# A change to a kernel

A Trainium2 kernel in Tile. Each change is traced through the code before it is run; then its result is given, and at the end why.

## The inputs

From the reference program:

~~~python
D_MODEL = 1024
BATCH = 1
SEQ = 1024
DEPTH = 1
EPS = 1e-6
N_BRANCH = 3
BRANCH_WIDTH = D_MODEL // 2
GLA_HEADS = 4
GLA_DV = BRANCH_WIDTH // GLA_HEADS
GLA_DK = GLA_DV // 2
GLA_RANK = 16
GLA_TAU = 16.0
GLA_CHUNK = 16
GLA_QK = GLA_HEADS * GLA_DK
GLA_V = GLA_HEADS * GLA_DV
SC_WIDTH = BRANCH_WIDTH
CONV_K = 3
DIL_PATTERNS = ((128, 1), (512, 4), (2048, 16))
DIL_GROUPS = len(DIL_PATTERNS)
DIL_HEADS = 4
DIL_HD = BRANCH_WIDTH // DIL_HEADS
DIL_W = DIL_GROUPS * DIL_HEADS * DIL_HD
DIL_BLOCK = 128
ROPE_THETA = 10000.0
D_FF = 2816
IN_SIZES = (GLA_QK, GLA_QK, GLA_V, GLA_V, GLA_RANK,
            SC_WIDTH, SC_WIDTH, SC_WIDTH,
            DIL_W, DIL_W, DIL_W)
IN_COLS = sum(IN_SIZES)
kernel_name = "hybrid_gated_gla_shortconv_dilated_attn"
_drawn_inputs = setup_inputs
def setup_inputs(seed: int = 0) -> dict:
    key = jax.random.key(seed)
    ks = jax.random.split(key, 24)
    f32 = jnp.float32
    def nrm(k, shape, scale):
        return jax.random.normal(k, shape, f32) * scale
    def gain(k, shape):
        return 1.0 + 0.02 * jax.random.normal(k, shape, f32)
    x = jax.random.normal(ks[0], (BATCH, SEQ, D_MODEL), f32)
    offset = jax.random.randint(ks[1], (BATCH, 1), 0, 4096, dtype=jnp.int32)
    positions = (offset + jnp.arange(SEQ, dtype=jnp.int32)[None, :]).astype(jnp.int32)
    return {
        "x": x,
        "positions": positions,
        "w_in": nrm(ks[2], (DEPTH, D_MODEL, IN_COLS), D_MODEL ** -0.5),
        "w_alpha_up": nrm(ks[3], (DEPTH, GLA_RANK, GLA_QK), GLA_RANK ** -0.5),
        "b_alpha": nrm(ks[4], (DEPTH, GLA_QK), 0.1),
        "gla_norm_g": gain(ks[5], (DEPTH, GLA_DV)),
        "sc_conv_w": nrm(ks[6], (DEPTH, CONV_K, SC_WIDTH), CONV_K ** -0.5),
        "w_gate": nrm(ks[7], (DEPTH, D_MODEL, N_BRANCH * D_MODEL), D_MODEL ** -0.5),
        "b_gate": nrm(ks[8], (DEPTH, N_BRANCH * D_MODEL), 0.02),
        "w_branch": nrm(ks[9], (DEPTH, N_BRANCH, BRANCH_WIDTH, D_MODEL), BRANCH_WIDTH ** -0.5),
        "w_mix_out": nrm(ks[10], (DEPTH, D_MODEL, D_MODEL), D_MODEL ** -0.5),
        "pre_mix_g": gain(ks[11], (DEPTH, D_MODEL)),
        "post_mix_g": gain(ks[12], (DEPTH, D_MODEL)),
        "pre_ffn_g": gain(ks[13], (DEPTH, D_MODEL)),
        "post_ffn_g": gain(ks[14], (DEPTH, D_MODEL)),
        "w_ff_gate": nrm(ks[15], (DEPTH, D_MODEL, D_FF), D_MODEL ** -0.5),
        "w_ff_up": nrm(ks[16], (DEPTH, D_MODEL, D_FF), D_MODEL ** -0.5),
        "ff_conv_w": nrm(ks[17], (DEPTH, CONV_K, D_FF), CONV_K ** -0.5),
        "ff_conv_b": nrm(ks[18], (DEPTH, D_FF), 0.02),
        "w_ff_down": nrm(ks[19], (DEPTH, D_FF, D_MODEL), D_FF ** -0.5),
    }
def setup_inputs(seed=0):
    import zlib
    import numpy as np
    out = dict(_drawn_inputs(seed))
    spreads = {}
    factors = {'b_alpha': 3.052,
     'gla_norm_g': 5.73,
     'b_gate': 8.0,
     'post_mix_g': 3.507,
     'pre_ffn_g': 3.299,
     'post_ffn_g': 4.964,
     'ff_conv_b': 4.892}
    for name, (base, spread) in spreads.items():
        noise = np.random.default_rng([zlib.crc32(name.encode()), seed]).standard_normal(out[name].shape)
        drawn = base * np.exp(spread * noise) if base else spread * noise
        out[name] = __import__('jax').numpy.asarray(drawn.astype(out[name].dtype))
    for name, factor in factors.items():
        out[name] = (out[name] * factor).astype(out[name].dtype)
    return out
~~~

## The kernel

This version passes the check below. Parts that the changes do not touch are left out, as marked.

~~~python
import math
from contextlib import ExitStack, nullcontext
import numpy as np
import concourse.bass as bass
from concourse import mybir
from concourse._compat import with_exitstack
F32 = mybir.dt.float32
F32R = mybir.dt.float32r
I32 = mybir.dt.int32
U8 = mybir.dt.uint8
AF = mybir.ActivationFunctionType
OP = mybir.AluOpType
T = 1024
D = 1024
FF = 2816
EPS = 1e-6
HD = 128
SCALE = HD ** -0.5
THETA = 10000.0
IN_COLS = 7696
COL_GQ, COL_GK, COL_GV, COL_GO, COL_A = 0, 256, 512, 1024, 1536
COL_SB, COL_SC, COL_SX = 1552, 2064, 2576
COL_DQ, COL_DK, COL_DV = 3088, 4624, 6160
NEG = -1.0e30
K_ID, K_MA, K_M2, K_INV = 0, 128, 384, 512
K_ALL = 513
M_ID, M_LV = 0, 128
M_ALL = 128 + 7 * 64
C_BG, C_SW, C_FW, C_FB, C_BA = 0, 24, 36, 102, 124
C_ALL = 126
# ... lines 31 to 48 left out
def two_pi_parts():
    parts, rest = [], 2.0 * math.pi
    for _ in range(5):
        e = math.floor(math.log2(rest))
        q = 2.0 ** (e - 5)
        v = math.floor(rest / q) * q
        parts.append(v)
        rest -= v
    parts.append(rest)
    return parts
@with_exitstack
def trunk(ctx: ExitStack, tc, x, positions, w_in, w_alpha_up, b_alpha, gla_norm_g, sc_conv_w,
# ... lines 61 to 63 left out
    V, S, G, PE = nc.vector, nc.scalar, nc.gpsimd, nc.tensor
    main = ctx.enter_context(tc.tile_pool(name="main", bufs=1))
    rawp = ctx.enter_context(tc.tile_pool(name="raw", bufs=3))
    wp = ctx.enter_context(tc.tile_pool(name="wp", bufs=2))
    sm = ctx.enter_context(tc.tile_pool(name="sm", bufs=2))
    psum = ctx.enter_context(tc.tile_pool(name="psum", bufs=1, space=bass.MemoryType.PSUM))
    dram = ctx.enter_context(tc.tile_pool(name="dram", bufs=1, space=bass.MemoryType.DRAM))
    def pt(tag, name):
        return psum.tile([128, 512], F32, name=name, tag=tag,
                         bufs={"g": 4, "s": 2, "t": 1, "o": 1}[tag])
    def slot(tag, shape, dt=F32, name=None):
        return main.tile(shape, dt, name=name or tag, tag=tag)
    d_sig = dram.tile([3 * D, T], F32, name="d_sig")
    d_ysc = dram.tile([512, T], F32, name="d_ysc")
    d_qk = dram.tile([2, 1536, T], F32, name="d_qk")
    d_gqk = dram.tile([512, T], F32, name="d_gqk")
    d_go = dram.tile([8, 128, 512], F32, name="d_go")
    d_v = dram.tile([3, T, 512], F32, name="d_v")
    d_x1 = dram.tile([T, D], F32, name="d_x1")
    d_act = dram.tile([FF, T], F32, name="d_act")
    d_st = [dram.tile([48, 128], F32, name=f"d_st{i}") for i in range(4)]
    d_c = [dram.tile([3, T], F32, name=f"d_c{i}") for i in range(4)]
    cst = main.tile([128, K_ALL], F32, name="cst")
# ... lines 87 to 90 left out
    mk = main.tile([128, M_ALL], U8, name="mk")
    identm = mk[:, :128]
    def row_bcast(dst, src, n, off=0):
        nc.sync.dma_start(dst, bass.AP(tensor=src.tensor, offset=src.offset + off, ap=[[0, 128], [1, n]]))
# ... lines 95 to 98 left out
    w_br2 = w_branch.rearrange("l b r c -> (l b r) c")
    w_mix2 = w_mix_out.rearrange("l r c -> (l r) c")
# ... lines 101 to 103 left out
    eps = main.tile([128, 1], F32, name="eps")
    V.memset(eps, EPS)
    S.activation(sm.tile([128, 1], F32, name="rq"), eps, AF.Sqrt)
    def rstd(ss, n, w=1):
        if w == 2:
            s1 = sm.tile([128, 1], F32, name="rs")
            V.tensor_tensor(s1, ss[:, :1], ss[:, 1:], op=OP.add)
            ss, w = s1, 1
        q = sm.tile([128, w], F32, name="rq")
        S.activation(q, ss, AF.Sqrt, bias=eps, scale=1.0 / n)
        v = sm.tile([128, w], F32, name="rv")
        V.tensor_scalar(v, ss, 1.0 / n, EPS, op0=OP.mult, op1=OP.add)
        r0 = sm.tile([128, w], F32, name="rr")
        V.reciprocal(r0, q)
        t = sm.tile([128, w], F32, name="rt")
# ... lines 119 to 124 left out
        r = sm.tile([128, w], F32, name="ro")
        V.tensor_tensor(r, r0, t, op=OP.mult)
        return r
    def split(h, l, src, eng=V):
        S.activation(h, src, AF.Copy)
        eng.tensor_tensor(l, src, h.bitcast(F32), op=OP.subtract)
    class W:
        pass
    def wload(aps, shape):
        raws = []
        for ap in aps:
            raws.append(rawp.tile([128, shape[0] // len(aps), shape[1]], F32, name="raw", tag="raw"))
            nc.sync.dma_start(raws[-1], ap)
        return raws
    def wunit(aps, shape, pool=None, raws=None, eng=V):
        u = W()
        a, n = shape
        if pool is None:
            u.h = wp.tile([128, a, n], F32R, name="wh", tag="wh")
            u.l = wp.tile([128, a, n], F32R, name="wl", tag="wl")
        else:
            u.h, u.l = pool
        step = a // len(aps)
        for i, ap in enumerate(aps):
            raw = raws[i] if raws else wload([ap], [step, n])[0]
            split(u.h[:, i * step:(i + 1) * step], u.l[:, i * step:(i + 1) * step], raw, eng)
        return u
    def cols_of(src, c0, n=256, k=8):
        v = src.rearrange("(k p) c -> p k c", p=128)
        h = k // 2
        return [v[:, :h, c0:c0 + n], v[:, h:k, c0:c0 + n]], [k, n]
    def wcols(src, c0, n=256, k=8):
        return wunit(*cols_of(src, c0, n, k))
    def gemm_row(ps, u, c0, kw, kx, xs, st, en):
        a, b = u.h[:, kw, c0:c0 + 128], u.l[:, kw, c0:c0 + 128]
        for h in range(2):
            PE.matmul(ps[h], a, xs[h][0][:, kx, :], start=st, stop=False)
        for h in range(2):
            PE.matmul(ps[h], a, xs[h][1][:, kx, :], start=False, stop=False)
        for h in range(2):
            PE.matmul(ps[h], b, xs[h][0][:, kx, :], start=False, stop=en)
    def gemm(wl_, c0, ks, xs, name):
        ps = [pt("g", f"{name}{h}") for h in range(2)]
        wh, wl = wl_
        nk = len(ks)
        for i, (kw, kx) in enumerate(ks):
            st, en = i == 0, i == nk - 1
            a = wh[:, kw, c0:c0 + 128]
            b = wl[:, kw, c0:c0 + 128]
            for h in range(2):
                PE.matmul(ps[h], a, xs[h][0][:, kx, :], start=st, stop=False)
            for h in range(2):
                PE.matmul(ps[h], a, xs[h][1][:, kx, :], start=False, stop=False)
            for h in range(2):
                PE.matmul(ps[h], b, xs[h][0][:, kx, :], start=False, stop=en)
        return ps
# ... lines 181 to 213 left out
    def seven(src, c0, B, Ts, tmp, dst, use):
# ... lines 215 to 219 left out
        for i in range(2):
            sets.append([wp.tile([128, 4, 4, 128], F32R, name=n, tag=n) for n in ("wh", "wl")])
# ... lines 222 to 224 left out
        G.tensor_tensor(s1, A21, A22, op=OP.add)
        split(*op(2), s1)
        G.tensor_tensor(s2, s1, A11, op=OP.subtract)
        split(*op(3), s2)
        G.tensor_tensor(s1, A12, s2, op=OP.subtract)
        split(*op(4), s1)
        G.tensor_tensor(A21, A11, A21, op=OP.subtract)
# ... lines 232 to 235 left out
        def prod(ps, a, b, first):
            for k in range(4):
                for n, (x, y) in enumerate(((0, 0), (0, 1), (1, 0))):
                    PE.matmul(ps, a[x][:, k], b[y][:, k], start=first and k == 0 and n == 0,
                              stop=k == 3 and n == 2, skip_group_check=not first)
        X, Y, Z = pt("g", "sX"), pt("s", "sY"), pt("g", "sZ")
# ... lines 242 to 246 left out
        V.tensor_tensor(c11, c11, Y, op=OP.add)
# ... lines 248 to 255 left out
        V.tensor_tensor(c12, c12, Z, op=OP.add)
        prod(X, op(5), tt(2), False)
        V.tensor_tensor(c22, c22, X, op=OP.add)
        use(0, 1, c12)
        use(1, 1, c22)
        def rest():
            prod(X, op(6), tt(3), False)
            use(1, 0, X)
        pending.append(rest)
    pending = []
    def last_product():
        while pending:
            pending.pop(0)()
    class Ring:
        def __init__(self, aps):
            self.aps, self.n = aps, 0
        def __call__(self, *_):
            self.n += 1
            return self.aps[(self.n - 1) % len(self.aps)]
    def halves_ring(tags=("t0", "t1", "t2")):
        ts = [slot(t, [128, 2, 512], name="ring") for t in tags]
        return Ring([t[:, i] for t in ts for i in range(2)])
    H = [[main.tile([128, 8, 512], F32R, name=f"H{h}{c}", tag=f"H{h}{c}") for c in "hl"] for h in range(2)]
    def to_channels(src, t, dst):
        hh, hl = dst[t // 4]
        c0 = (t % 4) * 128
        for q in range(2):
            p = pt("s", "tr")
            for k in range(4):
                PE.transpose(p[:, k * 128:(k + 1) * 128], src[:, (q * 4 + k) * 128:(q * 4 + k + 1) * 128], ident)
            pv = p.rearrange("p (k t) -> p k t", k=4)
            split(hh[:, q * 4:q * 4 + 4, c0:c0 + 128], hl[:, q * 4:q * 4 + 4, c0:c0 + 128], pv)
# ... lines 288 to 302 left out
    for t in range(8):
        xt = xg[t // 4][:, t % 4]
        ss = sm.tile([128, 1], F32, name="ss")
# ... lines 306 to 308 left out
        V.scalar_tensor_tensor(xt2, xt, r, gpre, op0=OP.mult, op1=OP.mult)
# ... lines 310 to 322 left out
    cols = main.tile([128, C_ALL], F32, name="cols")
# ... lines 324 to 326 left out
    ggl = main.tile([128, 128], F32, name="ggl")
    row_bcast(ggl, gla_norm_g, 128)
    wup = main.tile([32, 256], F32, name="wup")
# ... lines 330 to 333 left out
    TS = [slot(f"G{i}", [128, 2, 4, 512], F32R, name=f"T{i}") for i in range(4)]
    STMP = [fr[:, 3, :512], fr[:, 3, 512:]]
    def gate_out(dt):
        def use(i, l, c, to=None):
            d = dt + i
            o = to if to is not None else (ring() if (i, l) == (1, 0) else c)
            S.activation(o, c, AF.Sigmoid, bias=cols[:, C_BG + d:C_BG + d + 1])
            nc.sync.dma_start(d_sig[d * 128:(d + 1) * 128, l * 512:l * 512 + 512], o)
        return use
# ... lines 343 to 347 left out
        hs = lambda l: slice(l * 512, l * 512 + 512)
        def use_c(i, l, c):
            if (i, l) == (1, 0):
                S.activation(cx[1][:, hs(0)], c, AF.Copy)
        def use_x(i, l, c, jp=jp):
            V.tensor_tensor(cx[i][:, hs(l)], cx[i][:, hs(l)], c, op=OP.mult)
            if (i, l) in ((0, 1), (1, 0)):
                j = 2 * jp + i
                w = [cols[:, C_SW + 4 * a + j:C_SW + 4 * a + j + 1] for a in range(3)]
                S.activation(y[i], cx[i], AF.Copy, scale=w[2])
                V.scalar_tensor_tensor(y[i][:, 1:], cx[i][:, :T - 1], w[1], y[i][:, 1:], op0=OP.mult, op1=OP.add)
                V.scalar_tensor_tensor(y[i][:, 2:], cx[i][:, :T - 2], w[0], y[i][:, 2:], op0=OP.mult, op1=OP.add)
        def use_b(i, l, c, jp=jp):
            V.tensor_tensor(y[i][:, hs(l)], y[i][:, hs(l)], c, op=OP.mult)
            r = (2 * jp + i) * 128
            nc.sync.dma_start(d_ysc[r:r + 128, hs(l)], y[i][:, hs(l)])
# ... lines 364 to 368 left out
    pos = rawp.tile([128, T], I32, name="pos", tag="raw")
# ... lines 370 to 372 left out
    MAGIC = 1.5 * 2.0 ** 23
# ... lines 374 to 377 left out
    PI = 3.14159265
    V.tensor_scalar(nn, ang, PI, -2.0 * math.pi, op0=OP.is_gt, op1=OP.mult)
    V.tensor_tensor(ang, ang, nn, op=OP.add)
    V.tensor_scalar(nn, ang, -PI, 2.0 * math.pi, op0=OP.is_lt, op1=OP.mult)
    V.tensor_tensor(ang, ang, nn, op=OP.add)
# ... lines 383 to 391 left out
    DIL = (1, 4, 16)
    SW = Ring([fr[:, 2, :512], fr[:, 2, 512:]])
# ... lines 394 to 412 left out
    def gla_out(w):
        def use(i, l, c):
            o = ring() if (i, l) == (1, 0) else c
            if w == 0 or o is not c:
                S.activation(o, c, AF.Copy, scale=0.125 if w == 0 else 1.0)
            r = (2 * w + i) * 128
            nc.sync.dma_start(d_gqk[r:r + 128, l * 512:l * 512 + 512], o)
        return use
    seven(w_in2, COL_GQ, H, TS, STMP, ring, gla_out(0))
    seven(w_in2, COL_GK, H, TS, STMP, ring, gla_out(1))
    vops = Ring([wp.tile([128, 2, 4, 256], F32R, name=n, tag=n) for n in ("wh", "wl", "wh", "wl")])
    vsrc = [fr[:, i].rearrange("p (k c) -> p k c", k=4) for i in range(4)]
    vsrc = Ring(vsrc + [rawp.tile([128, 4, 256], F32, name="vsrc", tag="raw") for i in range(3)])
    vout = Ring([slot(t, [128, T], name="vout") for t in ("t0", "t1", "t2")])
    def seven_tok(g):
        v = w_in2.rearrange("(k p) c -> p k c", p=128)
        c0 = COL_DV + 512 * g
        A = {}
# ... lines 431 to 435 left out
        def op(src):
            o = vops()
            split(o[:, 0], o[:, 1], src)
            return o
        def add(o, a, b, how=OP.subtract):
            G.tensor_tensor(o, a, b, op=how)
            return o
        blk = lambda j, l: (H[l][0][:, 4 * j:4 * j + 4], H[l][1][:, 4 * j:4 * j + 4])
        tt = lambda i: (TS[i][:, 0], TS[i][:, 1])
        def prod(ps, a, b, first):
            for t in range(4):
                o = ps[t // 2][:, t % 2 * 256:t % 2 * 256 + 256]
                ts = slice(t * 128, t * 128 + 128)
                for k in range(4):
                    for n, (x, y) in enumerate(((0, 0), (1, 0), (0, 1))):
                        PE.matmul(o, b[y][:, k, ts], a[:, x, k], start=first and t % 2 == 0 and k == 0 and n == 0,
                                  stop=k == 3 and n == 2, skip_group_check=not first or t % 2 == 1)
        def copy(c, ps):
            for h in range(2):
                S.activation(c[:, h * 512:h * 512 + 512], ps[h], AF.Copy)
        def plus(c, ps):
            for h in range(2):
                V.tensor_tensor(c[:, h * 512:h * 512 + 512], c[:, h * 512:h * 512 + 512], ps[h], op=OP.add)
        def store(c, i, l):
            nc.sync.dma_start(d_v[g, l * 512:l * 512 + 512, i * 256:i * 256 + 256].rearrange("(t p) e -> p t e", p=128),
                              c.rearrange("p (t e) -> p t e", t=4))
        X = [pt("g", "vX") for h in range(2)]
# ... lines 463 to 466 left out
        Y = [pt("s", "vY") for h in range(2)]
# ... lines 468 to 470 left out
        Z = [pt("g", "vZ") for h in range(2)]
# ... lines 472 to 484 left out
        def rest():
            prod(X, o, tt(3), False)
            c21 = vout()
            copy(c21, X)
            store(c21, 1, 0)
# ... lines 490 to 494 left out
    PQ = slot("G1", [128, 4, T], name="gPQ")
    for j in range(4):
        nc.sync.dma_start(qk[:, j], d_gqk[j * 128:(j + 1) * 128])
    wa_raw = rawp.tile([128, 8, 16], F32, name="wa_raw", tag="raw")
    wa = rawp.tile([128, 8, 32], F32R, name="wa", tag="raw")
# ... lines 500 to 527 left out
    G.memset(PQ[:, 2:4], 0.0)
    gv = slot("G3", [128, 8, 512], name="gv")
    gsg = Ring([t[:, i] for t in (slot("t0", [128, 2, 512], name="sg0"), slot("t1", [128, 2, 512], name="sg1"))
                for i in range(2)])
    def tok_piece(u, name, tp):
        p = pt("g", name).rearrange("p (a c) -> p a c", a=2)
        for a in range(2):
            t = 2 * tp + a
            hh, hl = H[t // 4]
            cs = slice((t % 4) * 128, (t % 4) * 128 + 128)
            for k in range(8):
                PE.matmul(p[:, a], hh[:, k, cs], u.h[:, k], start=k == 0, stop=False)
                PE.matmul(p[:, a], hh[:, k, cs], u.l[:, k], start=False, stop=False)
                PE.matmul(p[:, a], hl[:, k, cs], u.h[:, k], start=False, stop=k == 7)
        return p
    def pieces():
# ... lines 544 to 548 left out
        for n in range(2):
            u = wcols(w_in2, COL_GO + n * 256)
            for tp in (2, 3, 0, 1):
                p = tok_piece(u, "gop", tp)
                sg = gsg()
                S.activation(sg, p.rearrange("p a c -> p (a c)"), AF.Silu)
                s4 = sg.rearrange("p (a e) -> p a e", e=128)
                G.tensor_tensor(s4, s4, ggl[:, None, :].to_broadcast([128, 4, 128]), op=OP.mult)
                nc.sync.dma_start(d_go[n * 4 + tp], sg)
                yield
    Sb = slot("G2", [128, 8, 4, 128], name="Sb")
    G.memset(Sb, 0.0)
    lv = slot("G4", [128, 4, T], name="lv")
    G.memset(lv, 0.0)
    qkf = qk.rearrange("p a t -> p (a t)")
    PQf = PQ.rearrange("p a t -> p (a t)")
    lvf = lv.rearrange("p a t -> p (a t)")
    def gla_diag():
        for bp in range(4):
            for w in range(2):
                bs = slice(w * 64, w * 64 + 64)
                p = pt("s", "gd").rearrange("p (c i) -> p c i", i=128)
                for c in range(4):
                    ts = slice((2 * bp + c // 2) * 128, (2 * bp + c // 2) * 128 + 128)
                    PE.matmul(p[:, c], qk[bs, 2 + c % 2, ts], qk[bs, c % 2, ts], start=True, stop=True)
                V.copy_predicated(Sb[:, 2 * bp:2 * bp + 2].rearrange("p b (a w) i -> p w (b a) i", w=2)[:, w],
                                  identm[:, None, :].to_broadcast([128, 4, 128]), p)
    def gla_level(l):
# ... lines 577 to 599 left out
        for bp in range(4):
            p = pt("s", "gs").rearrange("p (c i) -> p c i", i=128)
            for c in range(4):
                b, a = 2 * bp + c // 2, c % 2
                PE.matmul(p[:, c], ks[:, a, b * 128:b * 128 + 128],
                          lvf[:, (a * 8 + b) * 128:(a * 8 + b) * 128 + 128], start=True, stop=True)
            o = Sb[:, 2 * bp:2 * bp + 2].rearrange("p b h (n w s) -> p (b h) n w s", w=2, s=s)[:, :, :, 1]
            V.copy_predicated(o, m[:, None].to_broadcast([128, 8, 64 // s, s]),
# ... lines 608 to 613 left out
        for _ in range(2 if l else 3):
            next(more, None)
    for _ in more:
        pass
    def again(src, j, hi, lo, eng=V):
        raw = rawp.tile([128, T], F32, name="yr", tag="raw")
        nc.sync.dma_start(raw, src[j * 128:(j + 1) * 128])
        split(hi, lo, raw, eng)
    yh, yl, zh, zl = [main.tile([128, 4, T], F32R, name=f"y{t}", tag=t) for t in ("H0h", "H0l", "H1h", "H1l")]
    for j in range(4):
        again(d_ysc, j, zh[:, j], zl[:, j], G if j < 2 else V)
    b4 = slot("G4", [128, 4, T], name="dE")
    wps = Ring([wp.tile([128, 2, 4, 256], F32R, name=n, tag=n) for n in ("wh", "wl")])
    m01 = [wp.tile([128, 2, T], F32, name="m01", tag=n) for n in ("wh", "wl")]
    m01 = [t[:, i] for t in m01 for i in range(2)] + [b4[:, i] for i in range(4)]
    dec = sm.tile([128, 2, 8], F32, name="dec", bufs=1)
    S.activation(PQ[:, :2], PQ[:, :2], AF.Exp, scale=1.0 / 16.0)
# ... lines 631 to 642 left out
    ssg = sm.tile([128, 32], F32, name="ssg", bufs=1)
    state = None
    states = slot("t2", [128, 2, 2, 128], name="states")
    for b in range(8):
        po = [pt(tag, "go")[:, :256].rearrange("p (a e) -> p a e", a=2) for tag in "ot"]
        for h in range(4):
            bs = slice((h % 2) * 64, (h % 2) * 64 + 64)
            p = po[h % 2][:, h // 2]
            PE.matmul(p, Sb[:, b, h], gv[:, b, h * 128:h * 128 + 128], start=True, stop=b == 0)
            if b:
                PE.matmul(p, qk[bs, h // 2, b * 128:b * 128 + 128], state[bs, h // 2], start=False, stop=True)
        if b < 7:
            p2 = pt("s", "gst")[:, :256].rearrange("p (a e) -> p a e", a=2)
            for h in range(4):
                bs = slice((h % 2) * 64, (h % 2) * 64 + 64)
                PE.matmul(p2[bs, h // 2], kin[:, b, h * 64:h * 64 + 64], gv[:, b, h * 128:h * 128 + 128],
                          start=True, stop=True)
            new = states[:, b % 2]
            for a in range(2):
# ... lines 662 to 673 left out
    for n in range(2):
        for tp in range(4):
            sg = gsg()
            nc.sync.dma_start(sg, d_go[n * 4 + tp])
            y4 = gv[:, 2 * tp:2 * tp + 2, n * 256:n * 256 + 256].rearrange("p b (h e) -> p b h e", h=2)
            r4 = rg.rearrange("p (b h) -> p b h", h=4)[:, 2 * tp:2 * tp + 2, 2 * n:2 * n + 2]
            V.tensor_tensor(y4, y4, r4[:, :, :, None].to_broadcast([128, 2, 2, 128]), op=OP.mult)
            sgv = sg.rearrange("p (a c) -> p a c", a=2)
            G.tensor_tensor(sgv, sgv, gv[:, 2 * tp:2 * tp + 2, n * 256:n * 256 + 256], op=OP.mult)
            pT = pt("s", "yT")
# ... lines 684 to 687 left out
            split(yh[:, 2 * n:2 * n + 2, ts], yl[:, 2 * n:2 * n + 2, ts], pT.rearrange("p (h t) -> p h t", h=2))
    b0 = slot("G0", [128, 4, T], name="dA")
    b1 = slot("G1", [128, 4, T], name="dB")
    b2 = slot("G2", [128, 4, T], name="dC")
    b3 = slot("G3", [128, 4, T], name="dD")
    QK = Ring([b0[:, i] for i in range(4)] + [b1[:, i] for i in range(2)])
    VB = Ring([b2[:, i] for i in range(4)])
    OT = [b3[:, i] for i in range(4)] + [b1[:, i] for i in (2, 3)]
    SP = [slot(t, [128, 2, 512], name="sp") for t in ("t0", "t2")]
    SP = Ring([t[:, i] for t in SP for i in range(2)])
    PTs = slot("t1", [128, 2, 512], name="pts")
    def own(ap, g, h=None):
        return ap if g == 0 else ap.rearrange("p (m r) -> p r m", r=DIL[g])
    ORDER = [(j, g) for j in range(4) for g in (0, 1, 2)]
    qs, ks, vs = [[None] * 12 for _ in range(3)]
    def load_qk(n, w):
        j, g = ORDER[n]
        dst = QK()
        r = (g * 4 + j) * 128
        if g == 2 and w == 0:
            for h in range(2):
                nc.sync.dma_start(dst.rearrange("p (r h m) -> p h r m", h=2, r=16)[:, h],
                                  d_qk[w, r:r + 128, h * 512:h * 512 + 512].rearrange("p (r m) -> p r m", r=16))
        else:
            nc.sync.dma_start(dst, d_qk[w, r:r + 128])
        (qs, ks)[w][n] = dst
# ... lines 714 to 727 left out
    def keys(x, g, b0, b1):
        if g == 0:
            return x[:, b0 * 128:b1 * 128]
        if g == 1:
            return x.rearrange("p (h r m) -> p r h m", h=2, r=4)[:, b0 // 2, b0 % 2:b0 % 2 + b1 - b0]
        return x.rearrange("p (h r m) -> p r h m", h=2, r=16)[:, 2 * b0:2 * b0 + 2]
    stats = [None] * 4
    steps = {}
    def place(s):
        return (s // 4, s % 4, *ORDER[s // 4])
    def scores(s):
        n, bp, j, g = place(s)
        if s % 12 == 0:
            stats[j] = sm.tile([128, 48], F32, name="st", bufs=3)
# ... lines 742 to 746 left out
        for bb in range(2):
            b = 2 * bp + bb
            lo = 0 if prev[bb] else 128
            PE.matmul(ps[:, bb, lo:], q[:, b * 128:b * 128 + 128] if g == 2 else keys(q, g, b, b + 1), keys(k, g, b - 1 + lo // 128, b + 1), start=True, stop=True)
        for bb in range(2):
            b = 2 * bp + bb
# ... lines 753 to 757 left out
            nm = sm.tile([128, 1], F32, name="nm", bufs=4)
# ... lines 759 to 762 left out
    def turn(s):
        sb, prev = steps[s]
        pT = pt("to"[s % 2], "pT")
        parts = [(bb, w) for bb in range(2) for w in range(2) if w == 1 or prev[bb]]
        for i, (bb, w) in enumerate(parts):
            PE.transpose(pT[:, i * 128:i * 128 + 128], sb[:, bb, w * 128:w * 128 + 128], ident)
        S.activation(PTs[:, s % 2, :len(parts) * 128], pT[:, :len(parts) * 128], AF.Copy)
        steps[s] = parts, prev
    def values(s):
# ... lines 772 to 776 left out
        for i, (bb, w) in enumerate(parts):
            b = 2 * bp + bb
            c = (b % 4) * 128
            PE.matmul(po[:, c:c + 128], vs[n][:, b - 1 + w], PTs[:, s % 2, i * 128:i * 128 + 128],
                      start=w == 0 or not prev[bb], stop=w == 1)
        if bp % 2 == 1:
            ot = OT[j % 2 * 3 + g]
# ... lines 784 to 789 left out
    def combine(j):
# ... lines 791 to 797 left out
        R = RR[:, :768].rearrange("p (g s i) -> p g s i", g=3, s=2)
# ... lines 799 to 810 left out
        V.tensor_tensor(as_(M, 2), as_(M, 2), tok(2, 0), op=OP.max)
# ... lines 812 to 819 left out
        V.tensor_tensor(as_(Dn, 2), as_(Dn, 2), tok(2, 1), op=OP.add)
# ... lines 821 to 829 left out
        E = V if j == 3 else G
        for g in range(3):
            if g == 2 and j == 3:
                break
            E.tensor_tensor(ot[g], ot[g], cbs[g], op=OP.mult)
# ... lines 835 to 848 left out
    def branch_unit(b, dp):
        u = W()
        o = wps()
        u.h, u.l = o[:, 0], o[:, 1]
        late = b == 2 and dp == 1
        raw = late_raw if late else rawp.tile([128, 4, 256], F32, name="raw", tag="raw")
        late or nc.sync.dma_start(raw, w_br2[b * 512:b * 512 + 512].rearrange("(k p) c -> p k c", p=128)[:, :, dp * 256:dp * 256 + 256])
        split(u.h, u.l, raw, V if b == 1 and dp < 2 or b == 2 and dp < 2 else G)
        return u
    EARLY = 20
    PACE = [1] * 16 + [0, 1] * 16
    STEP = ("pe",)
    ALL = ("pe", "v", "s", "g", "d")
    FINAL = "c p 0 p x c 1 p y p c c c p p 2 c p p c p p c z c c c c"
    units, sigs = {}, {}
    def ahead(i):
        if i < 24 and i not in sigs:
            b, d = (1, 0, 2)[i // 8], i % 8
            if d % 2 == 0:
                units[i // 2] = branch_unit(b, d // 2)
            sigs[i] = SG() if b == 2 else rawp.tile([128, T], F32, name="sg", tag="raw")
            nc.sync.dma_start(sigs[i], d_sig[b * D + d * 128:b * D + (d + 1) * 128])
    def proj(i0, X, first):
        for d in range(8):
            i = i0 + d
            b = (1, 0)[i // 8]
            ahead(i)
            u, sg = units[i // 2], sigs[i]
            ps = [pt("g", f"p{b}{h}") for h in range(2)]
            for k in range(4):
                gemm_row(ps, u, d % 2 * 128, k, k, X, k == 0, k == 3)
                if k == 1 and i < 15:
                    ahead(i + 1)
                if k < 3:
                    yield
            o = m01[d] if first else sg
            for h in range(2):
                hs = slice(h * 512, h * 512 + 512)
                V.tensor_tensor(o[:, hs], sg[:, hs], ps[h], op=OP.mult)
            if not first:
                (V if d == 7 else G).tensor_tensor(m01[d], m01[d], sg, op=OP.add)
            yield
    places = {}
    def filler():
        yield from proj(0, halves_of(zh, zl), True)
        t = [main.tile([128, 4, T], F32, name=f"c{t}", tag=t) for t in ("H1h", "H1l")]
        places["cb"] = [t[0][:, i] for i in range(2)]
        places["rr"] = t[0][:, 2]
        places["vt"] = t[0][:, 3]
        places["yd"] = [t[1][:, i] for i in range(4)]
        yield from proj(8, halves_of(yh, yl), False)
    rest = filler()
    for i in range(EARLY):
        with tc.issue_after(ins.ins) if i else nullcontext():
            next(rest)
    for n in range(2):
# ... lines 905 to 907 left out
    ENGINES = dict(pe=mybir.EngineType.PE, v=V.engine, s=S.engine, g=G.engine, d=nc.sync.engine)
    last = {}
    def queued(f, *a, on=("pe",)):
        n0 = len(nc.cur_bb.bb.instructions)
        with ExitStack() as es:
            for e in on:
                if e in last:
                    es.enter_context(tc.issue_after(last[e]))
            f(*a)
        for i in nc.cur_bb.bb.instructions[n0:]:
            for e in on:
                if i.engine == ENGINES[e]:
                    last[e] = i
    queued(scores, 0)
    queued(scores, 1)
    queued(next, rest)
    queued(scores, 2)
    queued(next, rest)
    queued(turn, 0)
    sums = []
    for s in range(48):
        if s < 47:
            queued(turn, s + 1, on=STEP)
        if PACE[s]:
            queued(next, rest, None, on=STEP)
        if s + 3 < 48:
            queued(scores, s + 3, on=STEP)
        queued(values, s, on=STEP)
        for _ in range(PACE[s] - 1):
            queued(next, rest, None, on=STEP)
        n = s // 4 + 2
        if s % 4 == 0 and n < 12:
            load_qk(n, 0)
            load_qk(n, 1)
            load_v(n)
        if s % 12 == 11:
            sums.append(combine(s // 12))
        if sums and places and s < 47:
            queued(next, sums[0], None, on=STEP)
            if sums[0].gi_frame is None:
                sums.pop(0)
    SG = Ring([b1[:, 0], b1[:, 1], slot("t1", [128, T], name="m2"), slot("t2", [128, T], name="m2")])
    late_raw = slot("t0", [128, 4, 256], name="raw")
    nc.sync.dma_start(late_raw, w_br2[1024:1536].rearrange("(k p) c -> p k c", p=128)[:, :, 256:512])
    dh = slot("G0", [128, 4, T], F32R, name="dh")
    dl = slot("G2", [128, 4, T], F32R, name="dl")
    X2 = halves_of(dh, dl)
    for c in sums[:-1]:
        for _ in c:
            pass
    done = sums[-1]
    for what in FINAL.split():
        if what == "c":
            queued(next, done, None, on=ALL)
        elif what == "p":
            queued(next, rest, None, on=ALL)
        elif what in "xyz":
            queued(ahead, 16 + "xyz".index(what), on=ALL)
        else:
            i = int(what)
            queued(split, dh[:, i], dl[:, i], places["yd"][i], on=ALL)
    for _ in rest:
        raise ValueError
    Mg = [[main.tile([128, 8, 512], F32R, name=f"M{h}{c}", tag=f"H{h}{c}") for c in "hl"] for h in range(2)]
    def merge(d, ps, what=(0, 1)):
        m = sigs[16 + d]
        for i in what:
            for h in range(2):
                hs = slice(h * 512, h * 512 + 512)
                if i == 0:
                    V.tensor_tensor(m[:, hs], m[:, hs], ps[h], op=OP.mult)
                else:
                    V.tensor_tensor(m[:, hs], m[:, hs], m01[d][:, hs], op=OP.add)
                    split(Mg[h][0][:, d], Mg[h][1][:, d], m[:, hs])
    ahead(19)
    first = [[pt(t, "p2") for t in tags] for tags in ("gg", "gg", "ss", "to")]
    for ks_ in (range(3), range(3, 4)):
        for d in range(4):
            for k in ks_:
                gemm_row(first[d], units[8 + d // 2], d % 2 * 128, k, k, X2, k == 0, k == 3)
            if ks_[0] == 3:
                merge(d, first[d], (0,))
    for d in range(4):
        merge(d, None, (1,))
        ahead(20 + d)
    for d in range(4, 8):
        ps = gemm((units[8 + d // 2].h, units[8 + d // 2].l), d % 2 * 128, [(k, k) for k in range(4)], X2, "p2")
        merge(d, ps)
    v = w_mix2.rearrange("(k p) c -> p k c", p=128)
    mixw = [[None, None], [None, None]]
    def mix_unit(n, i, tag=None):
        pool = None
        if tag:
            w = slot(tag, [128, 2, 4, 512], F32R, name="mw")
            pool = w[:, 0], w[:, 1]
        mixw[n][i] = wunit([v[:, 4 * i + 2 * j:4 * i + 2 * j + 2, n * 512:n * 512 + 512] for j in range(2)], [4, 512],
                           pool=pool)
    mix_unit(0, 0)
    mix_unit(0, 1, "G3")
    mix_unit(1, 0)
    mix_unit(1, 1, "G4")
    gb = slot("G2", [128, 4, T], name="gb")
    row_bcast(gb[:, 0], post_mix_g, D)
    row_bcast(gb[:, 1], pre_ffn_g, D)
    F = [None, None]
    def mix_tile(t):
        hh, hl = Mg[t // 4]
        cs = slice((t % 4) * 128, (t % 4) * 128 + 128)
        ps = [pt("g", "mx") for n in range(2)]
        for n, k in [(n, k) for n in range(2) for k in range(8)]:
            wh, wl = mixw[n][k // 4].h[:, k % 4], mixw[n][k // 4].l[:, k % 4]
            PE.matmul(ps[n], hh[:, k, cs], wh, start=k == 0, stop=False)
            PE.matmul(ps[n], hh[:, k, cs], wl, start=False, stop=False)
            PE.matmul(ps[n], hl[:, k, cs], wh, start=False, stop=k == 7)
        return ps
    def norms(t, ps):
# ... lines 1024 to 1026 left out
        ss2 = sm.tile([128, 2], F32, name="ss2")
# ... lines 1028 to 1034 left out
        V.tensor_tensor(x1, x1, xt, op=OP.add)
        nc.sync.dma_start(d_x1[t * 128:(t + 1) * 128], x1)
        ss = sm.tile([128, 1], F32, name="ss")
        S.activation(h2, x1, AF.Square, accum_out=ss)
        r = rstd(ss, D)
        V.scalar_tensor_tensor(h2, x1, r, gb[:, 1], op0=OP.mult, op1=OP.mult)
        return h2
    def into_channels(t, h2):
        if t == 0:
            F[0] = [slot("G0", [128, 8, 512], F32R, name="F0h"), slot("G1", [128, 8, 512], F32R, name="F0l")]
        if t == 4:
            F[1] = [main.tile([128, 8, 512], F32R, name=f"F1{c}", tag=f"H0{c}") for c in "hl"]
        to_channels(h2, t, F)
    ps = mix_tile(0)
    for t in range(8):
        h2 = norms(t, ps)
        if t < 7:
            ps = mix_tile(t + 1)
        into_channels(t, h2)
    NCH = 11
    fb = slot("G2", [128, 4, T], name="fb")
    FT = [slot(t, [128, 2, 4, 512], F32R, name="FT") if t[0] == "G" else
          main.tile([128, 2, 4, 512], F32R, name="FT", tag=t) for t in ("H1h", "H1l", "G4", "G3")]
    def conv(ft, y, ps, hs=(0, 1)):
        w = [cols[:, C_FW + 22 * a + ft:C_FW + 22 * a + ft + 1] for a in range(3)]
        for h in hs:
            yy = y[:, h * 512:h * 512 + 512]
            S.activation(yy, ps[h], AF.Copy, scale=w[2])
            V.scalar_tensor_tensor(yy[:, 1:], ps[h][:, :511], w[1], yy[:, 1:], op0=OP.mult, op1=OP.add)
            V.scalar_tensor_tensor(yy[:, 2:], ps[h][:, :510], w[0], yy[:, 2:], op0=OP.mult, op1=OP.add)
            if h:
                V.scalar_tensor_tensor(yy[:, :1], ps[0][:, 511:], w[1], yy[:, :1], op0=OP.mult, op1=OP.add)
                V.scalar_tensor_tensor(yy[:, :2], ps[0][:, 510:], w[0], yy[:, :2], op0=OP.mult, op1=OP.add)
            S.activation(yy, yy, AF.Gelu_apprx_tanh, bias=cols[:, C_FB + ft:C_FB + ft + 1])
# ... lines 1069 to 1071 left out
    def gate_or_value(c, h, ps):
        f = c % 2
        if c < 2:
            pg[f][h] = ps
            conv(f, ys[f], pg[f], (h,))
        else:
            hs = slice(h * 512, h * 512 + 512)
            V.tensor_tensor(ys[f][:, hs], ys[f][:, hs], ps, op=OP.mult)
            if h:
                nc.sync.dma_start(d_act[f * 128:(f + 1) * 128], ys[f])
    gemm_by_part(first, F, "fg", 512, gate_or_value, [["g", "g", "t", "o"]] * 2)
    block_sums(F, fb, FT)
    ring = halves_ring()
    yring = Ring([fb[:, i] for i in (0, 1, 3)])
    STMP = [fb[:, 2, :512], fb[:, 2, 512:]]
    for c in range(1, NCH):
        got = {}
        y = [yring(), yring()]
        def use_g(i, l, ap, c=c, y=y, got=got):
            got[i, l] = ap
            if (i, l) in ((0, 1), (1, 0)):
                conv(2 * c + i, y[i], (got[i, 0], got[i, 1]))
        def use_u(i, l, ap, c=c, y=y):
            hs = slice(l * 512, l * 512 + 512)
            V.tensor_tensor(y[i][:, hs], y[i][:, hs], ap, op=OP.mult)
            if (i, l) in ((0, 1), (1, 0)):
                r = (2 * c + i) * 128
                nc.sync.dma_start(d_act[r:r + 128], y[i])
        seven(w_fg2, c * 256, F, FT, STMP, ring, use_g)
        seven(w_fu2, c * 256, F, FT, STMP, ring, use_u)
    last_product()
    acc = [main.tile([128, 2, 4, 512], F32, name="acc", tag=t) for t in ("H1h", "H1l")]
    C11, C12, C21, C22 = [t[:, i] for t in acc for i in range(2)]
    srcs = []
    for t in ("G0", "G1", "H0h"):
        u = slot(t, [128, 2, 2, 2, 512], name="src")
        srcs.append([u[:, i] for i in range(2)])
    tmps = [slot(t, [128, 2, 512], name="tmp") for t in ("t0", "t1", "t2")]
    pairs = Ring([(*u, t[:, 0], t[:, 1]) for u, t in zip(srcs, tmps)])
    places = [wp.tile([128, 4, 512], F32R, name=n, tag=n) for n in ("wh", "wl")]
    fb = slot("H0l", [128, 2, 4, 512], F32R, name="ops")
    places += [fb[:, i] for i in range(2)]
    places += [wp.tile([128, 4, 512], F32R, name=n, tag=n) for n in ("wh", "wl")]
    for t in ("G2", "G4", "G3"):
        fb = slot(t, [128, 2, 4, 512], F32R, name="ops")
        places += [fb[:, i] for i in range(2)]
    places = Ring(places)
    gpost = rawp.tile([128, D], F32, name="gpost", tag="raw")
    row_bcast(gpost, post_ffn_g, D)
    last_x1, order, taken = [], [], {}
    LEAD = 3
    behind = []
    def finish(t, ys):
        xt = rawp.tile([128, D], F32, name="x1r", tag="raw") if t < 4 else last_x1[t - 4]
        nc.sync.dma_start(xt, d_x1[t * 128:(t + 1) * 128])
        ss2 = sm.tile([128, 2], F32, name="ss2")
        for n in (1, 0):
            S.activation(pt("t", "sq"), ys[n], AF.Square, accum_out=ss2[:, n:n + 1])
        r = rstd(ss2, D, 2)
        for n in range(2):
            ns = slice(n * 512, n * 512 + 512)
            V.scalar_tensor_tensor(ys[n], ys[n], r, gpost[:, ns], op0=OP.mult, op1=OP.mult)
            (V if t >= 6 else G).tensor_tensor(ys[n], ys[n], xt[:, ns], op=OP.add)
            nc.sync.dma_start(out2[t * 128:(t + 1) * 128, ns], ys[n])
    def down(cs, first, last):
# ... lines 1137 to 1144 left out
        def operands(i, j):
            a, b, s, t = src[j]
            a11, a21, a12, a22 = a[:, 0, 0], a[:, 0, 1], a[:, 1, 0], a[:, 1, 1]
            b11, b12, b21, b22 = b[:, 0, 0], b[:, 0, 1], b[:, 1, 0], b[:, 1, 1]
            def sub(o, x, y, eng=G, op=OP.subtract):
                if eng is not G:
                    eng.tensor_tensor(o, x, y, op=op)
                    return
                with tc.issue_after(behind[0].ins) if behind else nullcontext():
                    behind[:] = [eng.tensor_tensor(o, x, y, op=op)]
            eb = V if first else G
            if i == 1:
# ... lines 1157 to 1176 left out
        def product(i):
            ops = []
            order.append(i)
            for j in range(n):
                o = places()
                for x, p in enumerate(operands(i, j)):
                    with tc.issue_after(taken[order[-1 - LEAD]].ins) if len(order) > LEAD and order[-1 - LEAD] in taken else nullcontext():
                        split(o[:, 2 * x], o[:, 2 * x + 1], p)
                ops.append(o)
            return ops
        def tile(ps, ops, t, start):
            ts = slice(t * 128, t * 128 + 128)
            for j, o in enumerate(ops):
                for x, (a, b) in enumerate(((0, 2), (0, 3), (1, 2))):
                    PE.matmul(ps, o[:, a, ts], o[:, b], start=start and j == 0 and x == 0,
                              stop=j == n - 1 and x == 2, skip_group_check=not start)
        def into(c, t, ps, fresh=False):
            if first and fresh:
                return S.activation(c[:, t], ps, AF.Copy)
            return V.tensor_tensor(c[:, t], c[:, t], ps, op=OP.add)
        if last:
            last_x1[:] = [src[j][i][:, f].rearrange("p a t -> p (a t)") for j in range(2) for f in (1, 0) for i in range(2)][:4]
        X = [pt("g", "fX") for t in range(4)]
        side = lambda: [pt(tag, "fZ") for tag in ("s", "s", "t", "o")]
        o = product(1)
        for t in range(4):
            tile(X[t], o, t, True)
            taken[1] = into(C11, t, X[t], True)
        o = product(2)
        Y = side()
        for t in range(4):
            tile(Y[t], o, t, True)
            taken[2] = into(C11, t, Y[t])
        o = product(5)
        Z = side()
        for t in range(4):
            tile(Z[t], o, t, True)
            taken[5] = into(C22, t, Z[t], True)
        o = product(6)
        for t in range(4):
            tile(X[t], o, t, False)
            taken[6] = into(C12, t, X[t], True)
        o = product(3)
        for t in range(4):
            tile(Z[t], o, t, False)
            taken[3] = into(C12, t, Z[t])
            if last:
                finish(t, (C11[:, t], C12[:, t]))
        o7, o4 = product(7), product(4)
        def p7(t):
            tile(X[t], o7, t, False)
            taken[7] = into(C22, t, X[t])
        p7(0)
        for t in range(4):
            if t < 3:
                p7(t + 1)
            tile(X[t], o4, t, False)
            taken[4] = into(C21, t, X[t], True)
            if last:
                finish(4 + t, (C21[:, t], C22[:, t]))
    down([0, 1], True, False)
    down([2, 3, 4], False, False)
    down([5, 6, 7], False, False)
    down([8, 9, 10], False, True)
_INS = ['x', 'positions', 'w_in', 'w_alpha_up', 'b_alpha', 'gla_norm_g', 'sc_conv_w', 'w_gate', 'b_gate',
        'w_branch', 'w_mix_out', 'pre_mix_g', 'post_mix_g', 'pre_ffn_g', 'post_ffn_g',
        'w_ff_gate', 'w_ff_up', 'ff_conv_w', 'ff_conv_b', 'w_ff_down']
_OUTS = [((1, 1024, 1024), 'float32')]
def kernel(**inputs):
# ... lines 1246 to 1252 left out
    for name, a in given:
        arrays[f"in_{name}_dram"] = a
        args.append(nc.dram_tensor(f"in_{name}_dram", a.shape, mybir.dt.from_np(a.dtype), kind="ExternalInput").ap())
    for i, (shape, dtype) in enumerate(_OUTS):
        dt = mybir.dt.from_np(np.dtype(dtype))
        args.append(nc.dram_tensor(f"out_{i}_dram", shape, dt, kind="ExternalOutput").ap())
    with _tile.TileContext(nc) as tc:
        trunk(tc, *args)
    r = _run(nc, [arrays], core_ids=[0])
    return r.results[0]["out_0_dram"]
~~~

## The check

Each version is built for the chip and then run in the instruction-level simulator with its race detector on. The run must end, and the outputs must be finite and agree with the reference within bounds. A version can fail by a data race, a semaphore race, a deadlock, NaN or inf, wrong values, a read of memory that it has not written, or a refusal by the build. The simulator fills memory that was never written with NaN and refuses most reads of bytes that still belong to an earlier tile. Tile gives a tile its slot at its first write; tiles of one tag take their slots in the order in which the code first writes them, while other ready work may be reordered; a deadlock over slots is found when the kernel is built.

## Change 1, to the kernel above

~~~diff
--- before.py
+++ after.py
@@ -859,13 +859,13 @@
     PACE = [1] * 16 + [0, 1] * 16
     STEP = ("pe",)
     ALL = ("pe", "v", "s", "g", "d")
-    FINAL = "c p 0 p x c 1 p y p c c c p p 2 c p p c p p c z c c c c"
+    FINAL = "c p 0 p x c 1 p y p c c c p p 2 c p p c p p z c c c c c"
     units, sigs = {}, {}
-    def ahead(i):
-        if i < 24 and i not in sigs:
-            b, d = (1, 0, 2)[i // 8], i % 8
-            if d % 2 == 0:
-                units[i // 2] = branch_unit(b, d // 2)
+    def ahead(i, gate=True):
+        b, d = (1, 0, 2)[i // 8], i % 8
+        if d % 2 == 0 and i // 2 not in units:
+            units[i // 2] = branch_unit(b, d // 2)
+        if gate and i not in sigs:
             sigs[i] = SG() if b == 2 else rawp.tile([128, T], F32, name="sg", tag="raw")
             nc.sync.dma_start(sigs[i], d_sig[b * D + d * 128:b * D + (d + 1) * 128])
     def proj(i0, X, first):
@@ -886,7 +886,7 @@
                 hs = slice(h * 512, h * 512 + 512)
                 V.tensor_tensor(o[:, hs], sg[:, hs], ps[h], op=OP.mult)
             if not first:
-                (V if d == 7 else G).tensor_tensor(m01[d], m01[d], sg, op=OP.add)
+                G.tensor_tensor(m01[d], m01[d], sg, op=OP.add)
             yield
     places = {}
     def filler():
@@ -948,7 +948,7 @@
                 sums.pop(0)
     SG = Ring([b1[:, 0], b1[:, 1], slot("t1", [128, T], name="m2"), slot("t2", [128, T], name="m2")])
     late_raw = slot("t0", [128, 4, 256], name="raw")
-    nc.sync.dma_start(late_raw, w_br2[1024:1536].rearrange("(k p) c -> p k c", p=128)[:, :, 256:512])
+    queued(nc.sync.dma_start, late_raw, w_br2[1024:1536].rearrange("(k p) c -> p k c", p=128)[:, :, 256:512], on=ALL)
     dh = slot("G0", [128, 4, T], F32R, name="dh")
     dl = slot("G2", [128, 4, T], F32R, name="dl")
     X2 = halves_of(dh, dl)
@@ -977,9 +977,15 @@
                 if i == 0:
                     V.tensor_tensor(m[:, hs], m[:, hs], ps[h], op=OP.mult)
                 else:
-                    V.tensor_tensor(m[:, hs], m[:, hs], m01[d][:, hs], op=OP.add)
+                    (G if d < 5 else V).tensor_tensor(m[:, hs], m[:, hs], m01[d][:, hs], op=OP.add)
                     split(Mg[h][0][:, d], Mg[h][1][:, d], m[:, hs])
-    ahead(19)
+    v = w_mix2.rearrange("(k p) c -> p k c", p=128)
+    mixw = [[None, None], [None, None]]
+    late, early = [[wp.tile([128, 4, 512], F32R, name=n, tag=n) for n in ("wh", "wl")] for _ in range(2)]
+    def mix_unit(n, i, pool, eng):
+        mixw[n][i] = wunit([v[:, 4 * i + 2 * j:4 * i + 2 * j + 2, n * 512:n * 512 + 512] for j in range(2)], [4, 512],
+                           pool=pool, eng=eng)
+    queued(ahead, 19, on=ALL)
     first = [[pt(t, "p2") for t in tags] for tags in ("gg", "gg", "ss", "to")]
     for ks_ in (range(3), range(3, 4)):
         for d in range(4):
@@ -987,25 +993,22 @@
                 gemm_row(first[d], units[8 + d // 2], d % 2 * 128, k, k, X2, k == 0, k == 3)
             if ks_[0] == 3:
                 merge(d, first[d], (0,))
-    for d in range(4):
-        merge(d, None, (1,))
-        ahead(20 + d)
+                if d == 1:
+                    queued(ahead, 20, False, on="d")
+    mw = slot("G3", [128, 2, 4, 512], F32R, name="mw")
+    with tc.issue_after(last["d"]):
+        mix_unit(0, 1, (mw[:, 0], mw[:, 1]), G)
+        for d in range(4):
+            merge(d, None, (1,))
+            ahead(20 + d)
+        mix_unit(0, 0, early, G)
     for d in range(4, 8):
         ps = gemm((units[8 + d // 2].h, units[8 + d // 2].l), d % 2 * 128, [(k, k) for k in range(4)], X2, "p2")
         merge(d, ps)
-    v = w_mix2.rearrange("(k p) c -> p k c", p=128)
-    mixw = [[None, None], [None, None]]
-    def mix_unit(n, i, tag=None):
-        pool = None
-        if tag:
-            w = slot(tag, [128, 2, 4, 512], F32R, name="mw")
-            pool = w[:, 0], w[:, 1]
-        mixw[n][i] = wunit([v[:, 4 * i + 2 * j:4 * i + 2 * j + 2, n * 512:n * 512 + 512] for j in range(2)], [4, 512],
-                           pool=pool)
-    mix_unit(0, 0)
-    mix_unit(0, 1, "G3")
-    mix_unit(1, 0)
-    mix_unit(1, 1, "G4")
+        if d == 5:
+            mw = slot("G1", [128, 2, 4, 512], F32R, name="mw")
+            mix_unit(1, 1, (mw[:, 0], mw[:, 1]), V)
+    mix_unit(1, 0, late, V)
     gb = slot("G2", [128, 4, T], name="gb")
     row_bcast(gb[:, 0], post_mix_g, D)
     row_bcast(gb[:, 1], pre_ffn_g, D)
~~~

### Trace

1. The hunks, in order.
- `FINAL`: `z` (that is `ahead(18)`) moves one `c` earlier.
- `ahead(i, gate=True)`: the unit and the gate load get separate guards; the `i < 24` guard goes. Touches `units`, `sigs`, rings `wps`, `SG`, tag `raw`.
- `proj`: the `m01[7]` add moves from V to G.
- The `late_raw` DMA (tag `t0`) is wrapped in `queued(..., on=ALL)`.
- `merge`: the add goes to G for `d < 5`.
- New tiles `late`, `early` on `wp` tags `wh`, `wl`; `mix_unit` takes a pool and an engine.
- `ahead(19)` is queued; `ahead(20, False)` is added after `merge(1, first[1], (0,))`.
- `mix_unit(0, 1)` into `G3` and `mix_unit(0, 0)` into `early` move ahead of the `d = 4..7` gemms; `mix_unit(1, 1)` moves from `G4` to `G1`, after `d == 5`; `mix_unit(1, 0)` fills `late` last.

2. `FINAL`. Both strings hold 12 `c` and 10 `p`; `x`, `y`, `z` keep their order. `x` gives `units[8]` and `sigs[16] = b1[:, 0]`, `y` gives `sigs[17] = b1[:, 1]`, `z` gives `units[9]` and `sigs[18]` in the new `t1` tile, `ahead(19)` takes the new `t2` tile. Does the earlier first write of `t1` wait on an old tile still needed by a later `c`? The old `t1` tile is `PTs`, read by `values`, whose last call is `s = 47`, before the loop. The interior of `combine` is left out, so its use of `t0`/`t1` in the moved step is not visible.

3. `ahead`. The largest argument is `20 + 3 = 23`, and `proj` calls `ahead(i + 1)` only for `i < 15`, so `i // 8 <= 2`. For even `i`, `i // 2 not in units` is true exactly once. `ahead(20, False)` builds `units[10]`; the later `ahead(20)` skips the unit and loads `sigs[20]`. Each unit and gate is still made once.

4. Ring `wps` has two entries: A (`wh` tile) and B (`wl` tile). Units 0 to 11 alternate, so `units[8]` is A, 9 is B, 10 is A, 11 is B. Does `units[10]` overwrite A while `units[8]` is needed? `units[8]` serves `d = 0, 1` (`8 + d // 2`). The write is traced under `ks_[0] == 3`, `d == 1`, after `gemm_row(first[1], units[8], 128, 3, 3, ...)`, the last read of it. `d = 2, 3` read B. `units[11]` is written at `ahead(22)`, after all `first` matmuls. Tile orders the overwrite behind those reads, since it is the same tile.

5. Ring `SG` has four entries: 16 and 20 share `b1[:, 0]`, 17 and 21 `b1[:, 1]`, 18 and 22 `t1`, 19 and 23 `t2`. `gate=False` leaves `sigs[20]` unloaded at the early call; `ahead(20 + d)` follows `merge(d, None, (1,))`, whose `split` is the last reader of `sigs[16 + d]`. No gate is overwritten early.

6. Engines. The two adds moved to G read and write `m`, `m01[d]`, `sg`, all SBUF. The multiply with `ps[h]` stays on V. `split(..., eng=G)` in `wunit` reads `raw` and `h` from SBUF and writes an F32R tile in SBUF, so no PSUM operand reaches GpSimd, which the Trainium skill ("PSUM — Partial Sum Buffer") forbids.

7. Slots of `wp`, `bufs=2` per tag. Live before the hunk: tag `wh` holds A and the first `m01` tile (`m01[0]`, `m01[1]`); tag `wl` holds B and the second (`m01[2]`, `m01[3]`). `m01[4..7]` are `b4` in `G4`. New tiles are `[128, 4, 512]` F32R, 8192 bytes, equal to `[128, 2, T]` F32, so no growth. `late` is created first, but slots go by first write: `early` is written at `mix_unit(0, 0, early, G)`, `late` at the end.
- `early` h needs a `wh` slot: the `m01` tile, last read in `merge(1, None, (1,))`, traced before it.
- `early` l needs a `wl` slot: freed after `merge(3, None, (1,))`, also before it.
- `late` h waits for A, last read by the gemm of `d = 5`; `late` l waits for B, last read at `d = 7`. Both precede `mix_unit(1, 0, late, V)`.
None of those readers depends on `early` or `late`; apart from the `split` that fills them, their only readers are in `mix_tile`.

8. Slot `G3`. `mw` replaces `b3`, which holds `OT[0..3]`. The last head `j = 3` uses `OT[3], OT[4], OT[5]`. All 12 `c` steps are traced before `mw`. Does releasing `b3` need something behind `mw`? Its readers are steps of `combine`, queued before `last["d"]`; `mw` comes after it. `[128, 2, 4, 512]` F32R is 16384 bytes, the size of `[128, 4, T]`.

9. Slot `G1`. `mw` replaces `b1`, which carries `sigs[20]` and `sigs[21]`, read by `merge(4, ps)` and `merge(5, ps)`. The new tile is made under `if d == 5` after `merge(d, ps)`. `d = 6, 7` use `t1`, `t2`, so `b1` is not touched again. The choice avoids `G4`, still read as `m01[6]`, `m01[7]`.

10. The successor in `G1` is `F0l`, first written in `into_channels(0, h2)`. `mixw[1][1]` now lives in `G1` and `mix_tile(t)` reads `mixw[n][k // 4]` for `n = 1`, `k = 4..7`, at every `t` from 0 to 7. So `F0l` gets its slot only after `mix_tile(7)` ends. In the passing code these weights sat in `G4`, whose successor `FT` comes after the loop. Does `mix_tile(7)` depend on `into_channels(0)`?

11. The loop: `mix_tile(0)`; `t = 0`: `norms(0)`, `mix_tile(1)`, `into_channels(0)`; `t = 1`: `norms(1)`, `mix_tile(2)`, `into_channels(1)`. In `to_channels`, `split(hh, hl, pv)` writes `hh` (G0) on S, then `hl` (`F0l`) on V, reading `pv` in a PSUM tile of tag `s`, two slots. The V subtract for `t = 0` blocks, so both `s` tiles stay held and the transposes of `t = 1, 2, ...` cannot get a slot. Those transposes are the readers of `h2` of tile 1 onward.

12. `mix_tile` takes two of four `g` banks, so `mix_tile(t + 2)` needs `norms(t)` to have consumed `ps`; `mix_tile(7)` needs the PSUM reads of `norms(0)` to `norms(5)`. `norms(t)` writes `h2` (`S.activation(h2, x1, AF.Square, ...)`), and each `h2` from `t = 1` on stays held. The lines that allocate `h2`, `x1`, `xt` are left out. The visible room is small: `raw` has three slots of 4096 bytes, `t0` to `t2` one each, and `gb[:, 2]`, `gb[:, 3]` are free. Five to six tiles of `[128, 1024]` held at once, beside `x1` and `xt`, would take nearly all of that. With any reuse of `h2` storage at depth below five, `norms` stalls on the unread `h2`, `mix_tile(7)` lacks banks, `G1` is never released, and the cycle is closed.

13. A second tie: `F[1]` takes tags `H0h`, `H0l` after `mix_tile(3)` releases `Mg[0]`; this adds no cycle. `G0` (`dh`) is free after the gemm of `d = 7`.

14. `raw` slots. `mix_unit(0, 1)` loads two raws after `units[10]`'s raw, each split at once; the `issue_after(last["d"])` edge points to an earlier DMA whose slot needs only earlier splits and the multiplies and adds of `proj`. `late_raw` waits for `SP`'s `t0` tile, released by `turn(47)`, traced earlier.

15. Weighing. Steps 3 to 9 and 14 close. Steps 10 to 12 give a cycle over slots: `F0l` waits for `mix_tile(7)`, which waits through the `g` banks and `h2` storage on transposes that wait for the `s` slots held by the write to `F0l`. It holds on every schedule unless `h2` is buffered very deep, which is left out but unlikely. The forecast is a deadlock found at build.

Verdict before the run: it deadlocks (chance of passing: 9 in 100).

### Result

The version deadlocked.

~~~text
DeadlockException: Deadlock detected!
Tile wh_10358 (needed by I-10362, InstActivation from kernel.py::129) is waiting for a slot of tag 'wh' (without tag= or offset=, a tile's tag is its name) of pool 'wp' (bufs=2); all of that tag's slots are held by wh_9215, wh_9217.
Tile raw_10374 (needed by I-10375, InstDMACopy from kernel.py::137) is waiting for a slot of tag 'raw' (without tag= or offset=, a tile's tag is its name) of pool 'raw' (bufs=3); all of that tag's slots are held by raw_10360, raw_10364, raw_10370.
Tile src_13283 (needed by I-13300, InstDMACopy from kernel.py::1147) is waiting for a slot of tag 'G0' of pool 'main' (bufs=1); all of that tag's slots are held by F0h_9678.
Tile F0l_9679 (needed by I-9686, InstTensorTensor from kernel.py::130) is waiting for a slot of tag 'G1' of pool 'main' (bufs=1); all of that tag's slots are held by mw_9453.
Tile tr_9781 (needed by I-9782, InstMatmult from kernel.py::285) is waiting for a slot of tag 's' of pool 'psum' (bufs=2); all of that tag's slots are held by tr_9680, tr_9687.
Tile h2_9899 (needed by I-9900, InstActivation from kernel.py::1033) is waiting for a slot of tag 't2' of pool 'main' (bufs=1); all of that tag's slots are held by h2_9697.
Tile xt_9997 (needed by I-9998, InstDMACopy from kernel.py::1028) is waiting for a slot of tag 't0' of pool 'main' (bufs=1); all of that tag's slots are held by xt_9896.
Tile mx_10034 (needed by I-10036, InstMatmult from kernel.py::1022) is waiting for a slot of tag 'g' of pool 'psum' (bufs=4); all of that tag's slots are held by mx_9832, mx_9833, mx_9933, mx_9934.
If the tiles on a line above must be live at the same time, raise bufs= for their tag or give some of them another tag.
  line 1262, in kernel: with _tile.TileContext(nc) as tc:
~~~

## Trying a fix

Steps 10 to 12 found it: F0l_9679 waits for G1, held by mw_9453; tr_9680 and tr_9687 hold tag s, h2_9697 holds t2, and four mx tiles hold g. F0l needs a slot free before mix_tile(0): G4, exchanged with FT, keeps the early G1 weights.

~~~diff
--- before.py
+++ after.py
@@ -1045,5 +1045,5 @@
     def into_channels(t, h2):
         if t == 0:
-            F[0] = [slot("G0", [128, 8, 512], F32R, name="F0h"), slot("G1", [128, 8, 512], F32R, name="F0l")]
+            F[0] = [slot("G0", [128, 8, 512], F32R, name="F0h"), slot("G4", [128, 8, 512], F32R, name="F0l")]
         if t == 4:
             F[1] = [main.tile([128, 8, 512], F32R, name=f"F1{c}", tag=f"H0{c}") for c in "hl"]
@@ -1058,5 +1058,5 @@
     fb = slot("G2", [128, 4, T], name="fb")
     FT = [slot(t, [128, 2, 4, 512], F32R, name="FT") if t[0] == "G" else
-          main.tile([128, 2, 4, 512], F32R, name="FT", tag=t) for t in ("H1h", "H1l", "G4", "G3")]
+          main.tile([128, 2, 4, 512], F32R, name="FT", tag=t) for t in ("H1h", "H1l", "G1", "G3")]
     def conv(ft, y, ps, hs=(0, 1)):
         w = [cols[:, C_FW + 22 * a + ft:C_FW + 22 * a + ft + 1] for a in range(3)]
~~~

G4 holds m01[4..7], last read by merge(7), which mix_tile(0) needs anyway, so F0l can start. FT in G1 waits for mix_tile(7), as it did in G4. All these tiles take 16384 bytes per partition, so space is unchanged. The src and ops tiles follow in G1 and G4 after last_product. The remaining risk is left-out code that names G1 or G4, or a fault elsewhere in the reordered loads. Chance of passing: 87 in 100.

The patched version passed the check.

The pass confirms that `F0l` in `G4` and `FT` in `G1` remove the wait; the version was not run on a chip. The patch cures the fault and keeps the early weight load. Neither hunk was tested alone. "`F0l` needs a slot free before `mix_tile(0)`" is too strict: one freed by `mix_tile(1)`, traced before `into_channels(0, h2)`, would also do. Moving `mix_unit(1, 1)` to `G4` after `merge(7, ps)` is another place, untried; it gives up the early load.

## Why change 1 failed

Pool `main` has `bufs=1`, so a tag passes to its next tile only when every reader of the present tile is done. The code gives `bufs=1`, and the message shows the one slot of `G1` held by `mw_9453`. The next tile's first write must therefore not be something that those readers wait for.

Before the change the `mix_unit(1, 1)` weights sat in `G4`, whose next tile `FT` is written after the loop, so no `mix_tile` waited on that write.

On a chip. The build stops while the instructions are being ordered, so no program exists and nothing reaches a chip.

The trace in hindsight. The forecast was right, by the real cause. Step 10 decided it, and steps 11 and 12 gave the chain.

Step 14 is false in "`SP`'s `t0` tile, released by `turn(47)`": `SP` is the ring t0, t0, t2, t2, so with one take per step `s = 47` uses entry 3, in `t2`, and the last printed read of `t0` is likely `turn(45)`; the lines that take from `SP` are left out.

Step 12 rested on left-out lines and a guess at the depth of `h2`; the message settles it: `h2_9899` waits for the one slot of tag `t2`, which `h2_9697` holds. Steps 2 and 8 rested on the left-out interior of `combine`; the message names no wait there, and the patched version, which keeps those parts of the change, passed.

To carry over. When a change moves a tile to another one-slot tag, find the next tile of that tag and check that no reader of the moved tile waits, through data or through slots, for that next tile's first write. A first write inside the loop that still reads the moved tile is the place to look.
